# A change to a kernel

A Trainium2 kernel in Tile. Each change is traced through the code before it is run; then its result is given, and at the end why.

## The inputs

From the reference program:

~~~python
D_MODEL = 1024
BATCH = 1
SEQ = 512
DEPTH = 2
RET_HEADS = 4
RET_DK = 128
RET_DV = 128
FOX_HEADS = 8
FOX_DH = 64
D_FF = 2816
CHUNK = 128
Q_BLOCK = 128
ROPE_BASE = 10000.0
EPS = 1e-6
RET_QK = RET_HEADS * RET_DK
RET_V = RET_HEADS * RET_DV
FOX_W = FOX_HEADS * FOX_DH
IN_SPLITS = (RET_QK, RET_QK, RET_V, RET_V, FOX_W, FOX_W, FOX_W, FOX_HEADS, D_MODEL, D_MODEL)
IN_COLS = sum(IN_SPLITS)
BLOCK = 128
NORM_EPS = 1e-6
SWA_WINDOW = 128
SWA_HEADS = 4
SWA_KV_HEADS = 2
SWA_HEAD_DIM = 64
CONV_WIDTH = 256
CONV_K = 3
MLA_HEADS = 4
MLA_Q_RANK = 256
MLA_KV_RANK = 128
MLA_NOPE_DIM = 64
MLA_ROPE_DIM = 32
MLA_V_DIM = 64
ROPE_THETA = 10000.0
SB_HEADS = 4
SB_HEAD_DIM = 64
GROUP_WIDTH = 256
N_GROUPS = 4
D_MIX = GROUP_WIDTH * N_GROUPS
A_Q = SWA_HEADS * SWA_HEAD_DIM
A_KV = SWA_KV_HEADS * SWA_HEAD_DIM
SB_W = SB_HEADS * SB_HEAD_DIM
D_IN = int(sum(IN_SIZES))
SPLIT_IDX = [int(v) for v in np.cumsum(IN_SIZES)[:-1]]
_drawn_inputs = setup_inputs
def setup_inputs(seed=0):
    out = dict(first_inputs(seed))
    for name, value in second_inputs(seed + 1).items():
        if name != "x":
            out[name + "_2"] = value
    return out
def setup_inputs(seed=0):
    import zlib
    import numpy as np
    out = dict(_drawn_inputs(seed))
    spreads = {}
    factors = {'ret_norm': 3.362,
     'norm_ffn2': 2.733,
     'attn_sinks_2': 8.0,
     'conv_b_2': 8.0,
     'mla_q_norm_2': 5.922,
     'mla_kv_norm_2': 3.596}
    for name, (base, spread) in spreads.items():
        noise = np.random.default_rng([zlib.crc32(name.encode()), seed]).standard_normal(out[name].shape)
        drawn = base * np.exp(spread * noise) if base else spread * noise
        out[name] = __import__('jax').numpy.asarray(drawn.astype(out[name].dtype))
    for name, factor in factors.items():
        out[name] = (out[name] * factor).astype(out[name].dtype)
    return out
~~~

## The kernel

This version passes the check below. Parts that the changes do not touch are left out, as marked.

~~~python
from contextlib import ExitStack
from itertools import islice
import numpy as np
import concourse.bass as bass
import concourse.tile as tile
from concourse import mybir
from concourse._compat import with_exitstack
F32 = mybir.dt.float32
F32R = mybir.dt.float32r
I32 = mybir.dt.int32
AF = mybir.ActivationFunctionType
ALU = mybir.AluOpType
AX = mybir.AxisListType
PSUM = bass.MemoryType.PSUM
P = 128
S = 512
D = 1024
NK = 8
NF = 22
EPS = 1e-6
NEG = -1.0e30
SMALL = {}
def _small_layout():
    off = 0
    def add(name, n):
        nonlocal off
        SMALL[name] = (off, n)
        off += n
# ... lines 29 to 45 left out
N_SMALL = _small_layout()
CST = {"ident": (0, 128), "T": (128, 512), "caus": (640, 128), "swa": (768, 256),
       "sadd": (1024, 128), "tri": (1152, 128), "smul": (1280, 128), "negones": (1408, 128)}
N_CST = 1536
WC = 1056
HALVES = (slice(0, 256), slice(256, 512))
WB = 4
def weave(main, fill, ratio):
    acc = 0.0
    for _ in main:
        acc += ratio
        while acc >= 1.0:
            acc -= 1.0
            if next(fill, None) is None:
                acc = -1e9
    drain(fill)
def drain(gen):
    for _ in gen:
        pass
def ahead(gens):
    gens = [iter(g) for g in gens]
    for i, g in enumerate(gens):
        if i == 0:
            next(g)
            yield 1
        for n, _ in enumerate(g):
            if n == 3 and i + 1 < len(gens):
                next(gens[i + 1])
            yield 1
def chain(*gens):
    for g in gens:
        yield from g
class Order:
    def __init__(self, tc, engine):
        self.tc, self.engine, self.last = tc, engine, None
    def __enter__(self):
        self.start = len(self.tc.nc.cur_bb.bb.instructions)
    def __exit__(self, *exc):
        for i in self.tc.nc.cur_bb.bb.instructions[self.start:]:
            if i.engine == self.engine:
                if self.last is not None:
                    self.tc.add_manual_dep(i, self.last.name, mybir.DependencyInfo(mybir.DependencyClass.NoSync, mybir.DependencyReason.DATA),
                                           reason="order")
                self.last = i
        return False
class Net:
    def __init__(self, ctx, tc, a):
# ... lines 93 to 95 left out
        self.cp = en(tc.tile_pool(name="const", bufs=1))
        self.xp = en(tc.tile_pool(name="xp", bufs=1))
        self.xgp = en(tc.tile_pool(name="xgp", bufs=16))
        self.wr = en(tc.tile_pool(name="wr", bufs=3))
        self.wh = en(tc.tile_pool(name="wh", bufs=WB))
        self.wl = en(tc.tile_pool(name="wl", bufs=WB))
        self.tp = en(tc.tile_pool(name="tp", bufs=6))
        self.rp = en(tc.tile_pool(name="rp", bufs=1))
        self.sp = en(tc.tile_pool(name="sp", bufs=2))
        self.ps = en(tc.tile_pool(name="ps", bufs=4, space=PSUM))
        cp = self.cp
        self.small = cp.tile([P, N_SMALL], F32, name="small")
        nc.scalar.dma_start(out=self.small, in_=a["small"])
        self.x = [self.xp.tile([P, S], F32, name=f"x{k}", tag=f"x{k}") for k in range(NK)]
        self.onesf = cp.tile([P, P], F32, name="onesf")
        nc.vector.memset(self.onesf, 1.0)
        self.one = self.onesf[:, 0:1]
    def constants(self):
        nc, cp, a = self.nc, self.cp, self.a
        self.identf = cp.tile([P, P], F32, name="identf")
        nc.sync.dma_start(out=self.identf, in_=a["cst"][:, 0:128])
        self.smul = cp.tile([P, P], F32, name="smul")
        o = CST["smul"][0]
        nc.sync.dma_start(out=self.smul, in_=a["cst"][:, o:o + 128])
        self.r = {}
        for nm in ("ident", "T", "caus", "swa", "sadd", "tri", "negones"):
            o, n = CST[nm]
            raw = self.t(name="craw")
            nc.sync.dma_start(out=raw[:, :n], in_=a["cst"][:, o:o + n])
            t = cp.tile([P, n], F32R, name=f"r_{nm}")
            nc.scalar.copy(t, raw[:, :n])
            self.r[nm] = t
    def t(self, name="t"):
        return self.tp.tile([P, S], F32, tag="t", name=name)
    PS_BUFS = {"mm": 3, "s": 2, "tp": 2, "pv": 1}
    def pst(self, tag, name="ps"):
        return self.ps.tile([P, S], F32, tag=tag, bufs=self.PS_BUFS[tag], name=name)
    def mmps(self):
        return self.pst("mm", "mmps")
    def col(self, name, i):
        o, _ = SMALL[name]
        return self.small[:, o + i:o + i + 1]
    def cols(self, name):
        o, n = SMALL[name]
        return self.small[:, o:o + n]
    def weights(self, src, n=1024):
        nc = self.nc
        raw = self.wr.tile([P, WC], F32, tag="raw", name="wraw")
        nc.sync.dma_start(out=raw[:, :n], in_=src)
        m = n // 2
        halves = []
        for i in range(2):
            r = raw[:, i * m:i * m + m]
            hi = self.wh.tile([P, WC // 2], F32R, tag="hi", name="whi")[:, :m]
            nc.scalar.copy(hi, r)
            lo = self.wl.tile([P, WC // 2], F32R, tag="lo", name="wlo")[:, :m]
            nc.vector.tensor_tensor(out=lo, in0=r, in1=hi.bitcast(F32), op=ALU.subtract)
            halves.append((hi, lo))
        def get(c, w):
            hi, lo = halves[c // m]
            c %= m
            return hi[:, c:c + w], lo[:, c:c + w]
        return get
    def acc(self, out, items, start=True, stop=True):
        mm = self.nc.tensor.matmul
        n = len(items)
        for i, (lh, ll, rh, rl) in enumerate(items):
            mm(out, lhsT=lh, rhs=rh, start=start and i == 0, stop=False)
            mm(out, lhsT=lh, rhs=rl, start=False, stop=False)
            mm(out, lhsT=ll, rhs=rh, start=False, stop=stop and i == n - 1)
    def split(self, hi, lo, src):
        self.nc.scalar.copy(hi, src)
        self.nc.vector.tensor_tensor(out=lo, in0=src, in1=hi.bitcast(F32), op=ALU.subtract)
    def split_scaled(self, hi, lo, src, scale):
        self.nc.scalar.activation(hi, src, AF.Copy, scale=scale)
        self.nc.vector.scalar_tensor_tensor(out=lo, in0=src, scalar=scale, in1=hi.bitcast(F32),
                                            op0=ALU.mult, op1=ALU.subtract)
    def rsqrt(self, out, ms, n):
        nc = self.nc
        y = self.sp.tile([P, 16], F32, tag="ny", name="ny")[:, :n]
        b = self.sp.tile([P, 16], F32, tag="nb", name="nb")[:, :n]
# ... lines 177 to 179 left out
        nc.vector.tensor_tensor(out=b, in0=b, in1=ms, op=ALU.mult)
        p = self.sp.tile([P, 16], F32, tag="np", name="np")[:, :n]
        nc.vector.tensor_scalar(out=p, in0=b, scalar1=0.375, scalar2=-1.25, op0=ALU.mult, op1=ALU.add)
        nc.vector.tensor_tensor(out=p, in0=p, in1=b, op=ALU.mult)
        nc.vector.scalar_tensor_tensor(out=y, in0=p, scalar=1.875, in1=y, op0=ALU.add, op1=ALU.mult)
        nc.vector.tensor_tensor(out=b, in0=y, in1=y, op=ALU.mult)
        nc.vector.scalar_tensor_tensor(out=b, in0=b, scalar=-0.5, in1=ms, op0=ALU.mult, op1=ALU.mult)
        nc.vector.scalar_tensor_tensor(out=out, in0=b, scalar=1.5, in1=y, op0=ALU.add, op1=ALU.mult)
    def colsum(self, out, *sqs):
        for i, sq in enumerate(sqs):
            n = sq.shape[-1] // 128
            for j in range(n):
                self.nc.tensor.matmul(out[:, j:j + 1], lhsT=sq[:, 128 * j:128 * j + 128], rhs=self.one,
                                      start=i == 0 and j == 0, stop=i == len(sqs) - 1 and j == n - 1)
    def bcast(self, out_ps, r):
        for j in range(r.shape[-1]):
            self.nc.tensor.transpose(out_ps[:, 128 * j:128 * j + 128], r[:, j:j + 1].to_broadcast([P, P]), self.identf)
    def smallcol(self, tag, n=4):
        return self.sp.tile([P, n], F32, tag=tag, name=tag)
    def norm_begin(self):
        self.xg = []
        self.sq = None
        self.sq2 = None
    def norm_half(self, k, gain, c):
        nc = self.nc
        if c.start == 0:
            self.xg.append(tuple(self.xgp.tile([P, S], F32R, tag="xg", name=n) for n in ("xh", "xl")))
        hi, lo = self.xg[k]
        self.split_scaled(hi[:, c], lo[:, c], self.x[k][:, c], gain)
        if k == 0:
            nc.scalar.activation(self.sq[:, c], self.x[k][:, c], AF.Square)
        else:
            q = self.t("sq")[:, c]
            nc.scalar.activation(q, self.x[k][:, c], AF.Square)
            nc.gpsimd.tensor_tensor(out=self.sq[:, c], in0=self.sq[:, c], in1=q, op=ALU.add)
    def norm_tile(self, k, gain, second=None):
        hi = self.xgp.tile([P, S], F32R, tag="xg", name="xh")
        lo = self.xgp.tile([P, S], F32R, tag="xg", name="xl")
        self.split_scaled(hi, lo, self.x[k], gain)
        self.xg.append((hi, lo))
        self.sq = self.add_square(self.sq, self.x[k])
        if second is not None:
            self.sq2 = self.add_square(self.sq2, self.x[k], scale=second)
    def add_square(self, acc, src, scale=1.0):
        nc = self.nc
        if acc is None:
            acc = self.t("sqa")
            nc.scalar.activation(acc, src, AF.Square, scale=scale)
            return acc
        q = self.t("sq")
        nc.scalar.activation(q, src, AF.Square, scale=scale)
        nc.gpsimd.tensor_tensor(out=acc, in0=acc, in1=q, op=ALU.add)
        return acc
    def rs_from(self, sq, width, tag, times=None, cs=None):
        nc = self.nc
        if cs is None:
            cs = self.pst("tp", "cs")
        sqs = sq if isinstance(sq, list) else [sq]
        n = sqs[0].shape[-1] // 128
        self.colsum(cs, *sqs)
        ms = self.smallcol("ms")[:, :n]
        nc.vector.tensor_scalar(out=ms, in0=cs[:, 0:n], scalar1=1.0 / width, scalar2=EPS, op0=ALU.mult, op1=ALU.add)
        r = self.smallcol(tag)[:, :n]
        self.rsqrt(r, ms, n)
        if times is not None:
            nc.vector.tensor_scalar(out=r, in0=r, scalar1=times, scalar2=None, op0=ALU.mult)
        return r
    def bc_sbuf(self, r, tag="rsb", pool=None, tile_of=None, bank="pv"):
        b = self.pst(bank, "bc")
        self.bcast(b, r)
        t = tile_of() if tile_of else (pool or self.rp).tile([P, S], F32, tag=tag, name=tag)
        self.nc.scalar.copy(t, b)
        return t
    def norm_end(self):
        self.rs = self.rs_from(self.sq, D, "rs")
        self.rsb = self.bc_sbuf(self.rs)
    def items(self, w, xs, base=0):
        return [w(base + 128 * k, 128) + xs[k] for k in range(len(xs))]
    def proj(self, src, xs=None, w=None):
        w = w or self.weights(src)
        ps = self.mmps()
        self.acc(ps, self.items(w, xs or self.xg))
        return ps
    def ffn(self, w_in, w_out, next_gain, last=False, first=False):
        nc = self.nc
        with self.tc.tile_pool(name="ffn", bufs=1) as up:
            us = []
            w0 = None
            if first:
                self.norm_begin()
                for k in range(NK):
                    nc.sync.dma_start(out=self.x[k], in_=self.a["xT"][k])
                    if k == 0:
                        w0 = self.weights(w_in[0])
                for k in range(NK):
                    self.norm_tile(k, self.col("nf10", k))
            xg = self.xg
            for i in range(NF):
                pa = self.proj(w_in[2 * i], xg, w0 if i == 0 else None)
                pb = self.proj(w_in[2 * i + 1], xg)
                if i == 0:
                    if first:
# ... lines 282 to 287 left out
                t2 = self.t("t2")
                nc.vector.tensor_tensor(out=t2, in0=pb, in1=rsb, op=ALU.mult)
                nc.vector.tensor_tensor(out=t2, in0=t1, in1=t2, op=ALU.mult)
                hi = up.tile([P, S], F32R, tag="u", bufs=2 * NF, name="uh")
                lo = up.tile([P, S], F32R, tag="u", bufs=2 * NF, name="ul")
                self.split(hi, lo, t2)
                us.append((hi, lo))
            if last:
                self.norm2_begin()
            else:
                self.norm_begin()
            n = 0
            for m in range(8):
                ps = self.mmps()
                for k in range(NF):
                    if n % 8 == 0:
                        wt = self.weights(w_out[n // 8])
                    self.acc(ps, [wt(128 * (n % 8), 128) + us[k]], start=k == 0, stop=k == NF - 1)
                    n += 1
                nc.vector.scalar_tensor_tensor(out=self.x[m], in0=ps, scalar=0.5, in1=self.x[m], op0=ALU.mult, op1=ALU.add)
                if last:
                    self.norm_tile(m, self.gfp[:, m:m + 1], self.col("nfin", m))
                else:
                    self.norm_tile(m, next_gain(m))
    def scale_rows(self, t, r, on_act):
        if on_act:
            self.nc.scalar.activation(t, t, AF.Copy, scale=r)
        else:
            self.nc.vector.tensor_scalar(out=t, in0=t, scalar1=r, scalar2=None, op0=ALU.mult)
    def softmax(self, ps, t, scale, bias=None):
        nc = self.nc
        mx = self.sp.tile([P, 1], F32, tag="mx", bufs=4, name="mx")
        if bias is not None:
            nc.vector.tensor_tensor_reduce(out=t, in0=ps, in1=bias, scale=1.0, scalar=-3.0e38, op0=ALU.add, op1=ALU.max, accum_out=mx)
            src = t
        else:
            nc.vector.tensor_reduce(out=mx, in_=ps, axis=AX.X, op=ALU.max)
            src = ps
        sm = self.sp.tile([P, 1], F32, tag="sm", bufs=4, name="sm")
        nc.vector.tensor_scalar(out=mx, in0=mx, scalar1=-scale, scalar2=None, op0=ALU.mult)
        nc.scalar.activation(t, src, AF.Exp, bias=mx, scale=scale, accum_out=sm)
        nc.vector.reciprocal(out=sm, in_=sm)
        self.scale_rows(t, sm, bias is None)
    def causal_pair(self, q_of, k_of, v_of, scale, bias, prob, ptile, evac):
        nc = self.nc
        mm = nc.tensor.matmul
        T = {}
        def place(e, i):
            key, o = ((("a", e), 0), (("m",), 256 * e), (("a", e), 128), (("b", e), 0))[i]
            if key not in T:
                T[key] = prob()
            return T[key][:, o:o + 128 * (i + 1)]
        def logits(i):
            n = 128 * (i + 1)
            sc = [self.pst("s", "sc")[:, :n] for _ in range(2)]
            ops = []
            for e in range(2):
                (qh, ql), (kh, kl) = q_of(e, slice(128 * i, n)), k_of(e, n)
                ops.append([(qh, kh), (qh, kl), (ql, kh)])
            for s3 in range(3):
                for e in range(2):
                    mm(sc[e], lhsT=ops[e][s3][0], rhs=ops[e][s3][1], start=s3 == 0, stop=False)
            for e in range(2):
                mm(sc[e][:, n - 128:n], lhsT=self.r["ident"], rhs=self.r["caus"], start=False, stop=True)
            for e in range(2):
                self.softmax(sc[e], place(e, i), scale, None if bias is None else bias[e][:, :n])
        def bank(kb, half, pv):
            qs = [i for i in (2 * half, 2 * half + 1) if i >= kb]
            w = 128 * len(qs)
            tp = self.pst("tp", "ptp")[:, :2 * w]
            for e in range(2):
                for n, i in enumerate(qs):
# ... lines 360 to 376 left out
    def mix(self, l, next_gain):
        nc, a = self.nc, self.a
        xg = self.xg
        w = a["mix_w"][l]
        C = {"rq": 0, "rk": 4, "rg": 8, "fq": 12, "fk": 16, "gr": 20, "gf": 28}
        with self.tc.tile_pool(name="mix", bufs=1) as mp:
            BUFS = {"A": 10, "c": 2, "v": 8, "qk": 10, "pt": 8, "raw": 8, "gt": 4}
            def mt(tag, dt=F32R, name=None):
                return mp.tile([P, S], dt, tag=tag, bufs=BUFS[tag], name=name or tag)
            def tok(src, n, banks, tts):
                ws = [self.weights(src[c][:, :4 * n], 4 * n) for c in range(2)]
                for tt in tts:
                    for k in range(NK):
                        sl = slice(128 * tt, 128 * tt + 128)
                        self.acc(banks[tt], [(xg[k][0][:, sl], xg[k][1][:, sl]) + ws[k // 4](n * (k % 4), n)],
                                 start=k == 0, stop=k == NK - 1)
            def v_evac(res, banks, half, rs):
                for tt in range(4):
                    c = slice(256 * half, 256 * half + 256)
                    self.split_scaled(res[tt][0][:, c], res[tt][1][:, c], banks[tt][:, 0:256], rs[:, tt:tt + 1])
            def pair_banks():
                b = [self.mmps(), self.mmps()]
                return [b[tt // 2][:, 256 * (tt % 2):256 * (tt % 2) + 256] for tt in range(4)]
# ... lines 400 to 405 left out
            z = self.sp.tile([P, 4, 8], F32, tag="ffz", name="ffz")
            e = self.sp.tile([P, 4, 8], F32, tag="ffe", name="ffe")
# ... lines 408 to 423 left out
            T = self.r["T"]
# ... lines 425 to 437 left out
            rcs = self.sp.tile([P, 16], F32, tag="rcs", name="rcs")
# ... lines 439 to 480 left out
            def ret_gate(h):
                ps = self.proj(w[C["rg"] + h], xg)
                g = self.t("g")
                nc.vector.tensor_tensor(out=g, in0=ps, in1=rsb, op=ALU.mult)
                th = self.t("th")
                nc.scalar.activation(th, g, AF.Tanh, scale=0.5)
                nc.vector.scalar_tensor_tensor(out=g, in0=th, scalar=1.0, in1=g, op0=ALU.add, op1=ALU.mult)
                nc.vector.scalar_tensor_tensor(out=raw[h], in0=raw[h], scalar=self.col(f"rn{l}", h), in1=g, op0=ALU.mult, op1=ALU.mult)
                yield 1
            def ret_norm():
                rr = self.smallcol("rr", 16)
                self.rsqrt(rr, rcs, 16)
                nc.vector.tensor_scalar(out=rr, in0=rr, scalar1=0.5, scalar2=None, op0=ALU.mult)
                for h in range(4):
                    b = self.pst("tp", "rbc")
                    self.bcast(b, rr[:, 4 * h:4 * h + 4])
                    nc.vector.tensor_tensor(out=raw[h], in0=raw[h], in1=b, op=ALU.mult)
                yield 1
            fv = []
            def fv_proj(half):
                if not fv:
                    fv.extend((mt("v"), mt("v")) for _ in range(4))
                fb = pair_banks()
                tok(a["mix_v"][l][2 + half], 256, fb, range(4))
                yield 1
                v_evac(fv, fb, half, rs)
                yield 1
            fqk = {}
            def fox_proj(p):
                r2 = fqk[p] = []
                for nm in ("fq", "fk"):
                    ps = self.proj(w[C[nm] + p], xg)
                    t = self.t("fqk")
                    nc.vector.tensor_tensor(out=t, in0=ps, in1=rsb, op=ALU.mult)
                    hi, lo = mt("qk"), mt("qk")
                    self.split(hi, lo, t)
                    r2.append((hi, lo))
                    yield 1
            yt = {}
            def fox_attn(p):
# ... lines 521 to 532 left out
                def rows(e):
                    return slice(64 * e, 64 * e + 64)
                def evac(half, pv):
                    for e in range(2):
                        nc.scalar.copy(yt[p][rows(e), 256 * half:256 * half + 256], pv[rows(e), 256 * e:256 * e + 256])
# ... lines 538 to 542 left out
            gates = {}
            def gate(nm, m, tile_of):
                ps = self.proj(w[C[nm] + m], xg)
                g = tile_of()
                nc.vector.tensor_tensor(out=g, in0=ps, in1=rsb, op=ALU.mult)
                nc.scalar.activation(g, g, AF.Tanh, scale=0.5)
                gates[nm, m] = g
                yield 1
# ... lines 551 to 607 left out
    def trig(self, cos, sin, ang):
        nc = self.nc
        nc.scalar.activation(cos, ang, AF.Abs)
        nc.vector.tensor_scalar(out=cos, in0=cos, scalar1=-1.0, scalar2=float(np.pi / 2), op0=ALU.mult, op1=ALU.add)
        nc.scalar.activation(cos, cos, AF.Sin)
        nc.scalar.activation(sin, ang, AF.Sin)
    def rope_tables(self, hp):
        nc, a = self.nc, self.a
        frq = hp.tile([P, 18], F32, name="frq")
# ... lines 617 to 619 left out
        self.cosq = hp.tile([P, S], F32, name="cosq")
        self.sinq = hp.tile([P, S], F32, name="sinq")
# ... lines 622 to 624 left out
        self.reduce_angle(ang, lambda dt, n: self.tp.tile([P, S], dt, tag="t", name=n))
        self.trig(self.cosq, self.sinq, ang)
        nc.vector.tensor_scalar(out=self.sinq, in0=self.sinq, scalar1=frq[:, 17:18], scalar2=None, op0=ALU.mult)
        pc = hp.tile([P, 4], I32, name="pc")
        nc.sync.dma_start(out=pc, in_=a["posc"])
        pf = hp.tile([P, 4], F32, name="pf")
        nc.vector.tensor_copy(pf, pc)
        self.cosk = hp.tile([P, 4, 16], F32, name="cosk")
        self.sink = hp.tile([P, 4, 16], F32, name="sink")
        nc.vector.tensor_tensor(out=self.sink, in0=pf.unsqueeze(2).to_broadcast([P, 4, 16]),
                                in1=frq[:, 0:16].unsqueeze(1).to_broadcast([P, 4, 16]), op=ALU.mult)
        self.reduce_angle(self.sink, lambda dt, n: self.tp.tile([P, S], dt, tag="t", name=n)[:, :64].rearrange("p (j c) -> p j c", j=4))
        self.trig(self.cosk, self.sink, self.sink)
    def hybrid(self, l, hp, rbp, out):
        nc, a = self.nc, self.a
        xg = self.xg
        w = a["hyb_w"][l]
        ident = self.r["ident"]
        mm = nc.tensor.matmul
        C = {"cq": 0, "ckv": 2, "aq": 3, "ak": 5, "dq": 6, "dk": 8, "bb": 10, "bc": 12, "bx": 14, "gate": 16}
        BUFS = {"qk": 13, "v": 10, "y": 8, "pt": 4, "pr": 8}
        def ht(tag, dt=F32R, name=None):
            return hp.tile([P, S], dt, tag=tag, bufs=BUFS[tag], name=name or tag)
# ... lines 648 to 728 left out
        def gate(i):
            ps = self.proj(w[C["gate"] + i], xg)
            g = self.t("g")
            nc.vector.tensor_tensor(out=g, in0=ps, in1=rsb, op=ALU.mult)
            th = self.t("th")
            tanhs.append(nc.scalar.activation(th, g, AF.Tanh, scale=0.5))
            y[i] = ht("y", F32)
            nc.vector.scalar_tensor_tensor(out=y[i], in0=th, scalar=1.0, in1=g, op0=ALU.add, op1=ALU.mult)
            yield 1
        zs = {}
        def residual_norm():
            rs0b = self.bc_sbuf(rs0, "rsb2", rbp)
            yield 1
            for m in range(NK):
                self.tc.keep_in_program_order(nc.vector.scalar_tensor_tensor(
                    out=self.x[m], in0=self.x[m], scalar=self.col("nfin", m), in1=rs0b, op0=ALU.mult, op1=ALU.mult))
                yield 1
        def group(gi, ts, bank="tp"):
            sqs = []
            for t in ts:
                q = self.t("gsq")
                nc.scalar.activation(q, t, AF.Square)
                sqs.append(q)
            gated(gi, ts)
            b = self.pst(bank, "gbc")
            r = self.rs_from(sqs, 256, "gr", 0.5, b)
            yield 1
            self.bcast(b, r)
            for i in (2 * gi, 2 * gi + 1):
                nc.vector.tensor_tensor(out=y[i], in0=y[i], in1=b, op=ALU.mult)
            yield 1
        def gated(gi, ts):
            for i, t in enumerate(ts):
                i += 2 * gi
                nc.vector.scalar_tensor_tensor(out=y[i], in0=t, scalar=self.col(f"ngrp{l}", i), in1=y[i], op0=ALU.mult, op1=ALU.mult)
        def operand(gi, tag):
            for i in (2 * gi, 2 * gi + 1):
                zs[i] = ht(tag, F32R, "zh"), ht(tag, F32R, "zl")
                self.split(*zs[i], y[i])
            yield 1
        def scaled(src, scale):
            ps = self.proj(src, xg)
            t = self.t("pq")
            if scale == 1.0:
                nc.vector.tensor_tensor(out=t, in0=ps, in1=rsb, op=ALU.mult)
            else:
                nc.vector.scalar_tensor_tensor(out=t, in0=ps, scalar=scale, in1=rsb, op0=ALU.mult, op1=ALU.mult)
            hi, lo = ht("qk"), ht("qk")
            self.split(hi, lo, t)
            return hi, lo
# ... lines 779 to 783 left out
        def swa():
            ya = hp.tile([P, 2, S], F32, tag="dq0", bufs=1, name="ya")
            for i in range(4):
# ... lines 787 to 790 left out
                for g in range(2):
# ... lines 792 to 799 left out
                    mx = self.sp.tile([P, 2], F32, tag="amx", bufs=4, name="amx")
                    sm = self.sp.tile([P, 2], F32, tag="asm", bufs=4, name="asm")
                    es = self.sp.tile([P, 2], F32, tag="aes", bufs=4, name="aes")
# ... lines 803 to 860 left out
        def mla_rope():
            ps = self.mmps()
            self.acc(ps, [mla["uq"](384 * k + 256, 128) + cq[k] for k in range(2)])
            t, sw = self.t("mr"), self.t("msw")
            nc.vector.tensor_tensor(out=t, in0=ps, in1=rqb, op=ALU.mult)
            nc.vector.stream_shuffle(out=sw, in_=t, mask=swap)
            nc.vector.tensor_tensor(out=sw, in0=sw, in1=self.sinq, op=ALU.mult)
            nc.vector.tensor_tensor(out=t, in0=t, in1=self.cosq, op=ALU.mult)
            nc.vector.tensor_tensor(out=t, in0=t, in1=sw, op=ALU.add)
            mla["r"] = t
            yield 1
        def mla_query(p):
            ps = self.mmps()
            self.acc(ps, [mla["uq"](384 * k + 128 * p, 128) + cq[k] for k in range(2)])
            for e in range(2):
                h = 2 * p + e
                t = self.t("mq")
                nc.vector.tensor_tensor(out=t[0:64], in0=ps[64 * e:64 * e + 64], in1=rqb[64 * e:64 * e + 64], op=ALU.mult)
                nc.scalar.copy(t[64:96], mla["r"][32 * h:32 * h + 32])
                qh, ql = ht("qk"), ht("qk")
                self.split(qh[0:96], ql[0:96], t[0:96])
                mla["q", h] = qh, ql
            yield 1
        yc = []
        def mla_attn(p):
            yt = ht("v", F32, "yc")
            yc.append(yt)
            def rows(e):
                return slice(64 * e, 64 * e + 64)
            def evac(half, pv):
                for e in range(2):
                    nc.scalar.copy(yt[rows(e), 256 * half:256 * half + 256], pv[rows(e), 256 * e:256 * e + 256])
            def v_of(kb):
                c = 256 * (kb % 2) + 128 * p
                hi, lo = mla["v"][kb // 2]
                return hi[:, c:c + 128], lo[:, c:c + 128]
            yield from self.causal_pair(
                lambda e, q: tuple(v[0:96, q] for v in mla["q", 2 * p + e]),
                lambda e, n: tuple(v[0:96, :n] for v in mla["k", 2 * p + e]),
                v_of, 96.0 ** -0.5, None, lambda: ht("pr", F32), lambda: ht("pt"), evac)
        dqk = {}
        qpad = []
        def stick_pad():
            for i in range(2):
                v = hp.tile([P, 2, S], F32R, tag=f"dq{i}", bufs=1, name="dq")
                for e in range(2):
                    nc.gpsimd.memset(v[64 - 64 * e:128 - 64 * e, e].bitcast(F32), 0.0)
                qpad.append(v)
        def steps(src, evac):
            wt = self.weights(src)
            yield 1
            ps = self.mmps()
            for k in range(NK):
                self.acc(ps, [wt(128 * k, 128) + xg[k]], start=k == 0, stop=k == NK - 1)
                if k < NK - 1:
                    yield 1
            evac(ps)
            yield 1
        def stick_key(p):
            def evac(ps):
                t = self.t("pq")
                nc.vector.tensor_tensor(out=t, in0=ps, in1=rsb, op=ALU.mult)
                dqk["k", p] = ht("qk"), ht("qk")
                self.split(*dqk["k", p], t)
            return steps(w[C["dk"] + p], evac)
        def stick_query(p):
            def evac(ps):
                t = dqk["q", p] = self.t("pq")
                nc.vector.scalar_tensor_tensor(out=t, in0=ps, scalar=0.125, in1=rsb, op0=ALU.mult, op1=ALU.mult)
            return steps(w[C["dq"] + p], evac)
        def stick_pads(p):
            for e in range(2):
                bs = slice(64 * e, 64 * e + 64)
                self.split(qpad[0][bs, e], qpad[1][bs, e], dqk["q", p][bs])
            yield 1
        yd = [None, None]
        nl, zs_, pvs, hl = {}, {}, {}, {}
        def both(t, w):
            return t.rearrange("p (e c) -> p e c", e=2)[:, :, 256 - w:]
        def width(half, kb):
            return 128 * (2 * half + 2 - max(2 * half, kb))
        def stick_logits(u):
            p, half, kb = u
            w_ = width(half, kb)
            q0 = max(2 * half, kb)
            qs, ks = slice(128 * q0, 128 * q0 + w_), slice(128 * kb, 128 * kb + 128)
            z = zs_[u] = self.pst(("s", "tp")[len(zs_) % 2], "dz")
            z3 = both(z, w_)
            (qh, ql), (kh, kl) = qpad, dqk["k", p]
            for i, (lh, r) in enumerate(((kh, qh), (kh, ql), (kl, qh))):
                mm(z3, lhsT=lh[:, ks], rhs=r[:, :, qs], start=i == 0, stop=i == 2 and kb < 2 * half)
            if kb >= 2 * half:
                mm(z3[:, :, 0:128], lhsT=ident, rhs=self.r["sadd"].unsqueeze(1).to_broadcast([P, 2, P]), start=False, stop=True)
            t = hp.tile([P, S], F32, tag="lk", bufs=2, name="lk")
            t3 = both(t, w_)
            nc.scalar.activation(t3, z3, AF.Abs)
            table(nc.scalar.activation(t3, t3, AF.Exp, scale=-1.0))
            table(nc.scalar.activation(t3, t3, AF.Ln, bias=self.one))
            nc.vector.scalar_tensor_tensor(out=t3, in0=z3, scalar=0.0, in1=t3, op0=ALU.max, op1=ALU.add)
            nl[u] = ht("pr"), ht("pr")
            self.split(both(nl[u][0], w_), both(nl[u][1], w_), t3)
        def stick_probs(u):
# ... lines 963 to 966 left out
            top = kb == 2 * half + 1
            for i, v in enumerate(nl[u]):
                mm(z3, lhsT=self.r["tri"], rhs=both(v, w_), start=False, stop=top and i == 1, skip_group_check=True)
            for k2 in range(kb + 1, 2 * half + 2):
                w2 = width(half, k2)
                for i, v in enumerate(nl[p, half, k2]):
                    mm(both(z, w2), lhsT=self.r["negones"], rhs=both(v, w2), start=False, stop=k2 == 2 * half + 1 and i == 1,
                       skip_group_check=True)
            t = self.t("sa")
            t3 = both(t, w_)
            table(nc.scalar.activation(t3, z3, AF.Exp))
            hl[u] = both(ht("pt"), w_), both(ht("pt"), w_)
            self.split(*hl[u], t3)
        def stick_values(u):
            p, half, kb = u
            if yd[p] is None:
                yd[p] = ht("v", F32, "yd")
            c = 256 * (kb % 2) + 128 * p
            vh, vl = dv[kb // 2][0][:, c:c + 128], dv[kb // 2][1][:, c:c + 128]
            top = kb == 2 * half + 1
            if top:
                pvs[p, half] = self.pst("pv", "dpv")
            pv = pvs[p, half]
            p3 = both(pv, width(half, kb))
            h3, l3 = hl[u]
            if kb == 2 * half:
                mm(p3[:, :, 0:128], lhsT=vh, rhs=h3[:, :, 0:128], start=False, stop=False)
                mm(p3[:, :, 128:], lhsT=vh, rhs=h3[:, :, 128:], start=False, stop=False)
            else:
                mm(p3, lhsT=vh, rhs=h3, start=top, stop=False)
            mm(p3, lhsT=vh, rhs=l3, start=False, stop=False)
            mm(p3, lhsT=vl, rhs=h3, start=False, stop=kb == 0)
            if kb == 0:
                for e in range(2):
                    bs = slice(64 * e, 64 * e + 64)
                    nc.scalar.copy(yd[p][bs, 256 * half:256 * half + 256], pv[bs, 256 * e:256 * e + 256])
        def stick(fills, hooks):
            units = [(p, half, kb) for p in range(2) for half, kb in ((0, 1), (0, 0), (1, 3), (1, 2), (1, 1), (1, 0))]
            order = Order(self.tc, mybir.EngineType.PE)
            n = len(units)
            for i in range(n + 2):
                for g in hooks.get(i, ()):
                    drain(g)
                for stage in range(3):
                    with order:
                        if stage == 0 and i < n:
                            stick_logits(units[i])
                        if stage == 1 and 2 <= i:
                            stick_values(units[i - 2])
                        if stage == 2 and 1 <= i <= n:
                            stick_probs(units[i - 1])
                    with order:
                        for _ in range(fills[i][stage]):
                            next(fill, None)
                if i == n // 2 - 1:
                    with order:
                        for _ in range(99):
                            if ("q", 1) in dqk:
                                break
                            next(fill)
                    drain(stick_pads(1))
        H1 = 10
        FS = [(1, 1, 1)] * 6 + [(2, 2, 2)] * 4 + [(1, 1, 1)] * 4
        yb = []
        def conv(i):
            u, t = self.t("cu"), ht("v", F32, "yb")
            cw = [self.col(f"cw{l}", 2 * j + i) for j in range(3)]
            def one(ps):
                nc.vector.tensor_tensor(out=u, in0=ps, in1=rsb, op=ALU.mult)
                nc.vector.tensor_tensor(out=u, in0=u, in1=rsb, op=ALU.mult)
            def two(ps):
                nc.vector.tensor_tensor(out=u, in0=ps, in1=u, op=ALU.mult)
                nc.vector.tensor_scalar(out=t, in0=u, scalar1=cw[2], scalar2=None, op0=ALU.mult)
                nc.vector.scalar_tensor_tensor(out=t[:, 1:], in0=u[:, :511], scalar=cw[1], in1=t[:, 1:], op0=ALU.mult, op1=ALU.add)
                nc.vector.scalar_tensor_tensor(out=t[:, 2:], in0=u[:, :510], scalar=cw[0], in1=t[:, 2:], op0=ALU.mult, op1=ALU.add)
            def three(ps):
                nc.vector.tensor_tensor(out=u, in0=ps, in1=rsb, op=ALU.mult)
                nc.vector.scalar_tensor_tensor(out=t, in0=t, scalar=self.col(f"cb{l}", i), in1=u, op0=ALU.add, op1=ALU.mult)
                yb.append(t)
            return ahead([steps(w[C[nm] + i], f) for nm, f in (("bc", one), ("bx", two), ("bb", three))])
        pre = []
        def set_table():
            with ExitStack() as st:
                for i in tanhs:
                    st.enter_context(self.tc.issue_after(i.ins))
                pre.append(nc.scalar.preload_act_table_set("natural_log_exp_and_others"))
            yield 1
        def table(i):
            self.tc.add_manual_dep(i.ins, pre[0].ins.name, mybir.DependencyInfo(mybir.DependencyClass.NoSync, mybir.DependencyReason.DATA),
                                   reason="table set")
        rn = residual_norm() if l == 0 else iter(())
        rn0 = [islice(rn, 1)] if l == 0 else []
        drain(chain(gate(0), gate(1)))
        weave(swa(), chain(mla_values(), mla_rope(), mla_query(0), mla_query(1), gate(4), gate(5), gate(6), gate(7), gate(2), gate(3), *rn0), 0.6)
        drain(set_table())
        stick_pad()
        weave(mla_attn(0), chain(stick_key(0), stick_query(0), stick_pads(0)), 2.0)
        weave(mla_attn(1), conv(0), 3.0)
        os_, outs, wts = {}, {}, {}
        early = (0, 1, 4, 5, 2, 3)
        def out_tile(m):
            os_[m] = ht("y", F32, "o")
        def out_early(m):
            wts[m] = self.weights(a["hyb_out"][l][m])
            yield 1
            outs[m] = self.mmps()
            for n, k in enumerate(early):
                self.acc(outs[m], [wts[m](128 * k, 128) + zs[k]], start=n == 0, stop=n == 5)
                yield 1
        def out_square(m, c):
            q = ht("v", F32, "sq")[:, c]
            nc.scalar.activation(q, os_[m][:, c], AF.Square)
            return q
        fill = chain(ahead([stick_key(1), stick_query(1), conv(1)]), ahead([out_early(0), out_early(1)]))
        hooks = {}
        if l == 0:
            for i in range(2, 10):
                hooks[i] = [islice(rn, 1)]
        for i, g in ((2, group(2, yc, "mm")), (3, operand(0, "qk")), (4, operand(2, "qk")), (H1, group(1, yb, "mm")), (H1, operand(1, "v"))):
            hooks.setdefault(i, []).append(g)
        stick(FS, hooks)
        drain(fill)
        sqs = []
        for t in yd:
            q = self.t("gsq")
            nc.scalar.activation(q, t, AF.Square)
            sqs.append(q)
        gated(3, yd)
        drain(operand(3, "pr"))
        out2 = {}
        for m in range(2):
            out2[m] = self.pst("s", "wo2")
            self.acc(out2[m], [wts[m](128 * k, 128) + zs[k] for k in (6, 7)])
        r = self.rs_from(sqs, 256, "gr", 0.5)
        b = self.bc_sbuf(r, tile_of=lambda: ht("pt", F32, "gb"))
        for i in (6, 7):
            nc.vector.tensor_tensor(out=y[i], in0=y[i], in1=b, op=ALU.mult)
        drain(operand(3, "pr"))
        sq = None
        for m in range(6):
            out_tile(m)
            if m < 2:
                nc.vector.tensor_tensor(out=os_[m], in0=out2[m], in1=b, op=ALU.mult)
                nc.vector.tensor_tensor(out=os_[m], in0=outs[m], in1=os_[m], op=ALU.add)
            else:
                wt = self.weights(a["hyb_out"][l][m])
                ps = self.mmps()
                self.acc(ps, [wt(128 * k, 128) + zs[k] for k in early + (6, 7)])
                nc.scalar.copy(os_[m], ps)
            q = out_square(m, slice(0, S))
            if sq is None:
                sq = q
            else:
                nc.gpsimd.tensor_tensor(out=sq, in0=sq, in1=q, op=ALU.add)
        wts = [self.weights(a["hyb_out"][l][m]) for m in (6, 7)]
        out_tile(6)
        out_tile(7)
        if l == 0:
            self.norm_begin()
            self.sq = ht("v", F32, "sqh")
        pin = self.tc.keep_in_program_order
        def project(c, sqs):
            sqs.append(sq[:, c])
            for m in (6, 7):
                ps = self.mmps()[:, 0:256]
                self.acc(ps, [wts[m - 6](128 * k, 128) + tuple(v[:, c] for v in zs[k]) for k in range(8)])
                nc.scalar.copy(os_[m][:, c], ps)
                sqs.append(out_square(m, c))
                yield 1
        def residual(c, sqs):
            pb = self.pst("pv", "pb")[:, 0:256]
            self.bcast(pb, self.rs_from(sqs, D, "rsp"))
            yield 1
            for k in range(NK):
                o, x = os_[k][:, c], self.x[k][:, c]
                pin(nc.vector.scalar_tensor_tensor(out=o, in0=o, scalar=self.col(f"npost{l}", k), in1=pb, op0=ALU.mult, op1=ALU.mult))
                pin(nc.vector.tensor_tensor(out=x, in0=x, in1=o, op=ALU.add))
                if l == 0:
                    self.norm_half(k, self.col("npre1", k), c)
                else:
                    nc.sync.dma_start(out=out[k][:, c], in_=x)
                yield 1
        first_sqs, second_sqs = [], []
        drain(project(HALVES[0], first_sqs))
        drain(project(HALVES[1], second_sqs))
        drain(residual(HALVES[0], first_sqs))
        drain(residual(HALVES[1], second_sqs))
    def norm2_begin(self):
        nc = self.nc
        self.norm_begin()
        self.gfp = self.cp.tile([P, 8], F32, name="gfp")
        nc.vector.tensor_tensor(out=self.gfp, in0=self.cols("nfin"), in1=self.cols("npre0"), op=ALU.mult)
@with_exitstack
def tile_kernel(ctx: ExitStack, tc: tile.TileContext, a: dict, out: bass.AP):
    net = Net(ctx, tc, a)
    for l in range(2):
        net.ffn(a["ffn1_in"][l], a["ffn1_out"][l], lambda k: net.col(f"nmx{l}", k), first=l == 0)
        net.mix(l, lambda k: net.col(f"nf2{l}", k))
        net.ffn(a["ffn2_in"][l], a["ffn2_out"][l], lambda k: net.col("nf11", k), last=l == 1)
    with tc.tile_pool(name="hyb", bufs=1) as hp, tc.tile_pool(name="rbp", bufs=2) as rbp:
        net.rope_tables(hp)
        for l in range(2):
            net.hybrid(l, hp, rbp, out)
def _pack(w):
    *b, k, m = w.shape
    w = w.reshape(*b, k // P, P, m // P, P)
    n = len(b)
    return np.ascontiguousarray(w.transpose(*range(n), n + 2, n + 1, n, n + 3)).reshape(*b, m // P, P, k)
def _pack_ffn_in(w):
    p = _pack(w)
    f = p.shape[1] // 2
    return np.ascontiguousarray(np.stack([p[:, :f], p[:, f:]], axis=2)).reshape(p.shape)
def _pack_ffn_out(w):
    p = _pack(w).reshape(2, 8, P, NF, P).transpose(0, 1, 3, 2, 4).reshape(2, NF, 8, P, P)
    return np.ascontiguousarray(p.transpose(0, 1, 3, 2, 4)).reshape(2, NF, P, 1024)
def _rope_table():
    half = 64
    inv = np.power(10000.0, -np.arange(0, 128, 2).astype(np.float64) / 128).astype(np.float32)
    ang = (np.arange(S, dtype=np.float32)[None, :] * inv[:, None]).astype(np.float64)
    c, s = np.cos(ang), np.sin(ang)
    return np.stack([np.concatenate([c, c]), np.concatenate([-s, s])]).astype(np.float32)
def _decay_table():
    lg = np.log1p(-np.exp2(-5.0 - np.arange(4.0)))
    d = np.arange(S)[None, :] - np.arange(P)[:, None]
    return np.stack([np.where(d >= 0, np.exp(g * np.maximum(d, 0)), 0.0) * 128.0 ** -0.5 for g in lg]).astype(np.float32)
# ... lines 1192 to 1194 left out
    def put(name, v):
        o, n = CST[name]
        c[:, o:o + n] = v
# ... lines 1198 to 1208 left out
def _layout(inp):
    f = {k: np.asarray(v) for k, v in inp.items()}
    a = {}
    a["xT"] = np.ascontiguousarray(f["x"][0].T).reshape(NK, P, S)
    a["ffn1_in"] = _pack_ffn_in(f["w_ffn1_in"])
    a["ffn1_out"] = _pack_ffn_out(f["w_ffn1_out"])
# ... lines 1215 to 1217 left out
    o = np.cumsum([0, 512, 512, 512, 512, 512, 512, 512, 8, 1024, 1024])
    part = {n: w[:, :, o[i]:o[i + 1]] for i, n in enumerate(("rq", "rk", "rv", "rg", "fq", "fk", "fv", "ff", "gr", "gf"))}
    a["mix_w"] = np.concatenate([_pack(part[n]) for n in ("rq", "rk", "rg", "fq", "fk", "gr", "gf")], axis=1)
    mv = np.zeros((2, 4, 2, P, WC), np.float32)
    ffk = part["ff"].reshape(2, 2, 4, P, 8).transpose(0, 1, 3, 2, 4)
    for i, n in enumerate(("rv", "fv")):
        v = part[n].reshape(2, 2, 4, P, 2, 256).transpose(0, 4, 1, 3, 2, 5)
        for h in range(2):
            if i == 0 and h == 0:
                mv[:, 0] = np.concatenate([v[:, 0], ffk], -1).reshape(2, 2, P, WC)
            else:
                mv[:, 2 * i + h, :, :, :1024] = v[:, h].reshape(2, 2, P, 1024)
    a["mix_v"] = mv
# ... lines 1231 to 1235 left out
    def put(name, v):
        o, n = SMALL[name]
        sm[:, o:o + n] = v
    def colsof(v):
        return v.reshape(-1, P).T
    for l in range(2):
        put(f"nf1{l}", colsof(f["norm_ffn1"][l]))
        put(f"nmx{l}", colsof(f["norm_mix"][l]))
        put(f"nf2{l}", colsof(f["norm_ffn2"][l]))
        put(f"rn{l}", colsof(f["ret_norm"][l]))
        put(f"bf{l}", f["b_forget"][l][None, :])
    put("nfin", colsof(f["norm_final"]))
    order = np.concatenate([np.arange(64) + 64 * h for h in (0, 2, 1, 3)])
    full = np.concatenate([order, np.arange(256, 1024)])
    for l in range(2):
# ... lines 1251 to 1253 left out
        put(f"ngrp{l}", colsof(f["group_norm_2"][l][full]))
        put(f"npost{l}", colsof(f["norm_post_2"][l]))
        put(f"cw{l}", colsof(f["conv_w_2"][l].reshape(-1)))
        put(f"cb{l}", colsof(f["conv_b_2"][l]))
        put(f"snk{l}", f["attn_sinks_2"][l][None, :])
    w = f["w_in_2"]
    names = ("aq", "ak", "av", "bb", "bc", "bx", "cq", "ckv", "kr", "dq", "dk", "dv", "gate")
    o = np.cumsum([0, 256, 128, 128, 256, 256, 256, 256, 128, 32, 256, 256, 256, 1024])
    part = {n: w[:, :, o[i]:o[i + 1]] for i, n in enumerate(names)}
    part["aq"] = part["aq"][:, :, order]
    part["gate"] = part["gate"][:, :, full]
    a["hyb_w"] = np.concatenate([_pack(part[n]) for n in ("cq", "ckv", "aq", "ak", "dq", "dk", "bb", "bc", "bx", "gate")], axis=1)
    kvd = np.concatenate([part["av"], part["dv"], part["kr"]], axis=2)
    a["hyb_kvd"] = kvd.reshape(2, 4, 2, P, 416).transpose(0, 1, 3, 2, 4).reshape(2, 4, P, 832)
# ... lines 1268 to 1271 left out
    a["hyb_ukv"] = kv.transpose(0, 1, 3, 2, 4).reshape(2, P, 512)
    a["hyb_out"] = _pack(f["w_out_2"][:, full])
    pos = f["positions_2"].reshape(S)
    a["posb"] = np.broadcast_to(pos, (P, S))
# ... lines 1276 to 1279 left out
    frq[:, 16] = np.tile(fr, 8)
    frq[:, 17] = np.tile(np.repeat([-1.0, 1.0], 16), 4)
# ... lines 1282 to 1285 left out
_OUT = ((NK, P, S), "float32")
def kernel(**inputs):
# ... lines 1288 to 1291 left out
    for name, v in _layout(inputs).items():
        v = np.ascontiguousarray(v)
        arrays[f"in_{name}_dram"] = v
        aps[name] = nc.dram_tensor(f"in_{name}_dram", v.shape, mybir.dt.from_np(v.dtype), kind="ExternalInput").ap()
    out = nc.dram_tensor("out_0_dram", _OUT[0], mybir.dt.from_np(np.dtype(_OUT[1])), kind="ExternalOutput").ap()
# ... lines 1297 to 1302 left out
~~~

## The check

Each version is built for the chip and then run in the instruction-level simulator with its race detector on. The run must end, and the outputs must be finite and agree with the reference within bounds. A version can fail by a data race, a semaphore race, a deadlock, NaN or inf, wrong values, a read of memory that it has not written, or a refusal by the build. The simulator fills memory that was never written with NaN and refuses most reads of bytes that still belong to an earlier tile. Tile gives a tile its slot at its first write; tiles of one tag take their slots in the order in which the code first writes them, while other ready work may be reordered; a deadlock over slots is found when the kernel is built.

## Change 1, to the kernel above

~~~diff
--- before.py
+++ after.py
@@ -204,14 +204,17 @@
         nc = self.nc
         if c.start == 0:
             self.xg.append(tuple(self.xgp.tile([P, S], F32R, tag="xg", name=n) for n in ("xh", "xl")))
-        hi, lo = self.xg[k]
-        self.split_scaled(hi[:, c], lo[:, c], self.x[k][:, c], gain)
+        nc.scalar.activation(self.xg[k][0][:, c], self.x[k][:, c], AF.Copy, scale=gain)
         if k == 0:
             nc.scalar.activation(self.sq[:, c], self.x[k][:, c], AF.Square)
         else:
             q = self.t("sq")[:, c]
             nc.scalar.activation(q, self.x[k][:, c], AF.Square)
             nc.gpsimd.tensor_tensor(out=self.sq[:, c], in0=self.sq[:, c], in1=q, op=ALU.add)
+    def norm_half_low(self, k, gain, c):
+        hi, lo = self.xg[k]
+        return self.nc.vector.scalar_tensor_tensor(out=lo[:, c], in0=self.x[k][:, c], scalar=gain, in1=hi[:, c].bitcast(F32),
+                                                   op0=ALU.mult, op1=ALU.subtract)
     def norm_tile(self, k, gain, second=None):
         hi = self.xgp.tile([P, S], F32R, tag="xg", name="xh")
         lo = self.xgp.tile([P, S], F32R, tag="xg", name="xl")
@@ -1026,7 +1029,7 @@
                             next(fill)
                     drain(stick_pads(1))
         H1 = 10
-        FS = [(1, 1, 1)] * 6 + [(2, 2, 2)] * 4 + [(1, 1, 1)] * 4
+        FS = [(1, 1, 1)] * 6 + [(2, 2, 2)] * 4 + [(1, 2, 1)] * 2 + [(1, 1, 0)] * 2
         yb = []
         def conv(i):
             u, t = self.t("cu"), ht("v", F32, "yb")
@@ -1061,27 +1064,28 @@
         drain(set_table())
         stick_pad()
         weave(mla_attn(0), chain(stick_key(0), stick_query(0), stick_pads(0)), 2.0)
-        weave(mla_attn(1), conv(0), 3.0)
+        weave(mla_attn(1), conv(0), 2.5)
         os_, outs, wts = {}, {}, {}
         early = (0, 1, 4, 5, 2, 3)
         def out_tile(m):
             os_[m] = ht("y", F32, "o")
-        def out_early(m):
-            wts[m] = self.weights(a["hyb_out"][l][m])
-            yield 1
-            outs[m] = self.mmps()
-            for n, k in enumerate(early):
-                self.acc(outs[m], [wts[m](128 * k, 128) + zs[k]], start=n == 0, stop=n == 5)
-                yield 1
+        def out_early():
+            for m in range(2):
+                wts[m] = self.weights(a["hyb_out"][l][m])
+            yield 1
+            for n, ks in enumerate(((0, 1, 4, 5), (2, 3))):
+                for m in range(2):
+                    if n == 0:
+                        outs[m] = self.mmps()
+                    for k in ks:
+                        self.acc(outs[m], [wts[m](128 * k, 128) + zs[k]], start=k == 0, stop=k == 3)
+                        yield 1
         def out_square(m, c):
             q = ht("v", F32, "sq")[:, c]
             nc.scalar.activation(q, os_[m][:, c], AF.Square)
             return q
-        fill = chain(ahead([stick_key(1), stick_query(1), conv(1)]), ahead([out_early(0), out_early(1)]))
+        fill = ahead([stick_key(1), stick_query(1), conv(1), out_early()])
         hooks = {}
-        if l == 0:
-            for i in range(2, 10):
-                hooks[i] = [islice(rn, 1)]
         for i, g in ((2, group(2, yc, "mm")), (3, operand(0, "qk")), (4, operand(2, "qk")), (H1, group(1, yb, "mm")), (H1, operand(1, "v"))):
             hooks.setdefault(i, []).append(g)
         stick(FS, hooks)
@@ -1097,8 +1101,10 @@
         for m in range(2):
             out2[m] = self.pst("s", "wo2")
             self.acc(out2[m], [wts[m](128 * k, 128) + zs[k] for k in (6, 7)])
-        r = self.rs_from(sqs, 256, "gr", 0.5)
-        b = self.bc_sbuf(r, tile_of=lambda: ht("pt", F32, "gb"))
+        bp = self.pst("pv", "gb")
+        self.bcast(bp, self.rs_from(sqs, 256, "gr", 0.5, bp))
+        b = ht("pt", F32, "gb")
+        nc.scalar.copy(b, bp)
         for i in (6, 7):
             nc.vector.tensor_tensor(out=y[i], in0=y[i], in1=b, op=ALU.mult)
         drain(operand(3, "pr"))
@@ -1110,9 +1116,10 @@
                 nc.vector.tensor_tensor(out=os_[m], in0=outs[m], in1=os_[m], op=ALU.add)
             else:
                 wt = self.weights(a["hyb_out"][l][m])
-                ps = self.mmps()
+                ps = self.pst("tp" if m < 4 else "mm", "wo")
                 self.acc(ps, [wt(128 * k, 128) + zs[k] for k in early + (6, 7)])
                 nc.scalar.copy(os_[m], ps)
+                drain(islice(rn, 2))
             q = out_square(m, slice(0, S))
             if sq is None:
                 sq = q
@@ -1137,14 +1144,21 @@
             pb = self.pst("pv", "pb")[:, 0:256]
             self.bcast(pb, self.rs_from(sqs, D, "rsp"))
             yield 1
-            for k in range(NK):
-                o, x = os_[k][:, c], self.x[k][:, c]
-                pin(nc.vector.scalar_tensor_tensor(out=o, in0=o, scalar=self.col(f"npost{l}", k), in1=pb, op0=ALU.mult, op1=ALU.mult))
-                pin(nc.vector.tensor_tensor(out=x, in0=x, in1=o, op=ALU.add))
-                if l == 0:
-                    self.norm_half(k, self.col("npre1", k), c)
-                else:
-                    nc.sync.dma_start(out=out[k][:, c], in_=x)
+            for n in range(NK + 2):
+                if n < NK:
+                    o = os_[n][:, c]
+                    pin(nc.vector.scalar_tensor_tensor(out=o, in0=o, scalar=self.col(f"npost{l}", n), in1=pb, op0=ALU.mult, op1=ALU.mult))
+                if 1 <= n <= NK:
+                    k = n - 1
+                    x = self.x[k][:, c]
+                    pin(nc.vector.tensor_tensor(out=x, in0=x, in1=os_[k][:, c], op=ALU.add))
+                    if l == 0:
+                        self.norm_half(k, self.col("npre1", k), c)
+                    else:
+                        nc.sync.dma_start(out=out[k][:, c], in_=x)
+                if l == 0 and n >= 2:
+                    k = n - 2
+                    pin(self.norm_half_low(k, self.col("npre1", k), c))
                 yield 1
         first_sqs, second_sqs = [], []
         drain(project(HALVES[0], first_sqs))
~~~

### Trace

1. The hunks, in the diff's order.
- `norm_half` keeps only the ACT write of `xg[k][0][:, c]`. New `norm_half_low` writes `xg[k][1][:, c]` on DVE (tag "xg", 16 slots).
- `FS`: the last four triples become two `(1, 2, 1)` and two `(1, 1, 0)`.
- The weave ratio of `mla_attn(1)` with `conv(0)` goes from 3.0 to 2.5.
- `out_early` becomes one generator. It loads both output weights before its first yield (tags "raw", "hi", "lo"), then runs k = 0, 1, 4, 5 for both m, then 2, 3 (tag "mm").
- `fill` becomes one `ahead` over four generators.
- The hooks that stepped `rn` at i = 2..9 go; `drain(islice(rn, 2))` appears in the loop over m.
- The group 3 scale uses one "pv" bank `bp` for the column sum and the broadcast, then a copy into a "pt" tile.
- Output tiles m = 2, 3 use tag "tp" in place of "mm".
- `residual` is staggered over `range(NK + 2)`.

2. `norm_half_low`. Trips at l = 0: n = 0 scales `os_[0]`. n = 1 scales `os_[1]`, adds into x[0] and writes hi[0]. n = 2 adds x[1], writes hi[1] and writes lo[0]. n = 8 handles x[7] and lo[6]; n = 9 handles lo[7]. Each lo half reads x[k] and hi[k] after both were written one trip earlier. `self.xg[k]` exists because `norm_half` appended it at trip k+1. The last reads of the old 16 "xg" tiles are projections traced before `residual`, so the new first writes (hi0, hi1, lo0, ...) get slots. The operands are the SBUF ones that `split_scaled` used, and `pin` receives the returned instruction. This closes.

3. `FS`. There are 12 units, so i runs 0..13 and needs 14 triples: 6 + 4 + 2 + 2 = 14. The sum is 18 + 24 + 8 + 4 = 54, as before. No index runs out.

4. Ratio 2.5. `weave` ends with `drain(fill)`, so `conv(0)` completes whatever the ratio is, and `yb[0]` exists before `stick`.

5. The yields of the new `fill`. `steps` yields once after `self.weights(src)`, seven times for k = 0..6, and once after `evac`: nine in all. `ahead` takes the first with `next`, so `stick_key(1)` gives 1 + 8 = 9. `stick_query(1)` was primed at n == 3 of the key and gives 8, for a total of 17. `conv(1)` is an inner `ahead` of three `steps`; its first yield is taken by priming, which leaves 8 + 8 + 8 = 24, for a total of 41. Slot 42 of `FS` is the last one of i = 9, and it is the first matmul step of `out_early`. At `H1 = 10`, `group(1, yb, "mm")` therefore finds both entries of `yb`. Eight steps for k in (0, 1, 4, 5) lie before any use of `zs[2]`, seven of them from i = 10 on, after the hook. Python raises no KeyError, as `zs[0]`, `zs[1]`, `zs[4]`, `zs[5]` come from hooks 3 and 4.

6. When are the weights of `out_early` loaded? The outer `ahead` holds `if n == 3 and i + 1 < len(gens): next(gens[i + 1])`, where n counts the yields of `conv(1)` after priming. Outer n = 3 falls inside the "bc" pass, not at the end of `conv(1)`. The inner `ahead` reaches its own n = 3 on the same step and primes "bx" first, then yields; then the outer one primes `out_early`. That single `next` runs `for m in range(2): wts[m] = self.weights(...)`, two loads. The inner priming of "bb" comes at inner n = 3 of "bx", which is outer n = 8 + 3 = 11.
So the loads in code order are: bc, bx, wo0, wo1, bb.

7. Slots of tag "hi". `WB = 4` and `self.wh` has `bufs=WB`. Each `weights` call writes two halves of 512 columns, with m = 1024 // 2. The sequence is:
- bc_0, bc_1, bx_0, bx_1: four slots full.
- wo0_0, wo0_1: take the slots of bc once its matmuls k = 0..3 and 4..7 are done. Those are ready work, so this proceeds.
- wo1_0, wo1_1: take the slots of bx once its eight groups are done. They need `xg` and an "mm" bank; this proceeds too.
- bb_0: needs one of wo0_0, wo0_1, wo1_0, wo1_1 released.
Tag "lo" in `self.wl` has the same four slots and the same order.

8. Can any of those four be released before bb_0 is written? `get` maps column 128 * k to half `c // 512`. Halves wo0_0 and wo1_0 serve k = 0, 1, 2, 3. Their last reads are `self.acc(outs[m], [wts[m](128 * k, 128) + zs[k]], ...)` with k = 2, 3. Halves wo0_1 and wo1_1 serve k = 4, 5, 6, 7, and k = 6, 7 are read by `self.acc(out2[m], ...)` after `stick` has ended.
`zs[2]` and `zs[3]` come from `operand(1, "v")`, which splits `y[2]` and `y[3]`. Those are scaled in `group(1, yb, "mm")`, which reads `yb[1]`. `yb[1]` is written in `three(ps)`, whose `ps` is the product with the "bb" weights.
The chain is: copy into bb_0 waits for a release of wo*_0; that release waits for the matmuls of k = 2, 3; those wait for `zs[2]` and `zs[3]`; those wait for `yb[1]`; that waits for the bb matmuls; those wait for bb_0. This is a cycle.
The other pair does not open it. The k = 6, 7 matmuls need `zs[6]`, `zs[7]` from `yd`, and within `stick` the `Order` on PE puts the bb matmuls ahead of the last stick units that finish `yd[1]`.

9. Could the loads of wo0 and wo1 be deferred behind bb? Tiles of one tag take their slots in the order in which the code first writes them, so bb_0 cannot overtake. Before the change, `chain(ahead([... conv(1)]), ahead([out_early(0), out_early(1)]))` loaded wo0 only after `conv(1)` was exhausted, and no weight load came between wo1 and the last reads of both. That explains why four slots sufficed there.

10. Remaining places. `rn` has 1 + 8 yields: `rn0` takes one, and m = 2..5 takes 2 × 4 = 8, before `residual` adds into x. At l = 1 `rn` is `iter(())`. `bp`: `colsum` writes columns 0..3, `ms` reads them, and the transposes then overwrite the bank after that read, the form `group` already uses with `b`. The accumulation of `outs[m]` starts at k == 0 and stops at k == 3, and each m holds its own "mm" bank; with both open, the third "mm" bank serves the group-1 sum and broadcast. Tag "tp" has two banks for m = 2, 3, which the copies release.

11. Weighing. Steps 2 to 5 and 10 show nothing that fails. The cycle of steps 7 and 8 is present on every schedule and in layer 0 already, because it follows from code order and four slots. It is met while slots are assigned at the build, before any value could be wrong. The forecast is a deadlock over the slots of tags "hi" and "lo".

Verdict before the run: it deadlocks (chance of passing: 4 in 100).

### Result

The version deadlocked.

~~~text
DeadlockException: Deadlock detected!
Tile dq_22847 (needed by I-22848, InstMemset from kernel.py::910) is waiting for a slot of tag 'dq1' of pool 'hyb' (bufs=1); all of that tag's slots are held by dq_19697.
Tile whi_20675 (needed by I-20676, InstTensorCopy from kernel.py::150) is waiting for a slot of tag 'hi' of pool 'wh' (bufs=4); all of that tag's slots are held by whi_20587, whi_20591, whi_20597, whi_20601.
Tile wraw_21109 (needed by I-21110, InstDMACopy from kernel.py::144) is waiting for a slot of tag 'raw' of pool 'wr' (bufs=3); all of that tag's slots are held by wraw_20673, wraw_21025, wraw_21067.
If the tiles on a line above must be live at the same time, raise bufs= for their tag or give some of them another tag.
  line 1311, in kernel: with tile.TileContext(nc, schedule_with_timeline_sim=True) as tc:
~~~

## Trying a fix

Steps 6 to 8 found this fault. whi_20675, fed from wraw_20673, is bb_0; whi_20587, whi_20591, whi_20597 and whi_20601 are the halves of wo0 and wo1, filling bufs=4. The repair must put both output loads behind the bb load; the `fill` line sets that order.

~~~diff
--- before.py
+++ after.py
@@ -1085,5 +1085,5 @@
             nc.scalar.activation(q, os_[m][:, c], AF.Square)
             return q
-        fill = ahead([stick_key(1), stick_query(1), conv(1), out_early()])
+        fill = chain(ahead([stick_key(1), stick_query(1), conv(1)]), out_early())
         hooks = {}
         for i, g in ((2, group(2, yc, "mm")), (3, operand(0, "qk")), (4, operand(2, "qk")), (H1, group(1, yb, "mm")), (H1, operand(1, "v"))):
~~~

The bb halves now precede wo0 and wo1, which reuse the bx and bb slots after matmuls that need no output weight. The first 41 fill steps finish `conv(1)`, step 42 loads both output weights, and 12 matmul steps fill the remaining slots of the 54. The first eight avoid `zs[2]` and `zs[3]`. Three "mm" banks suffice. The remaining risk is a fault the deadlock hid in the staggered `residual` or the shared `bp` bank; both traced clean. Chance of passing: 88 in 100.

The patched version passed the check.

The pass confirms that moving the output loads behind "bb" removes the cycle; the patched version was not run on a chip. It cures the fault but gives up priming `out_early` during `conv(1)`. "The repair must put both output loads behind the bb load" is too strong: by the slot count, wo0 may stay ahead, since bb can reuse the bx halves. Loading `wts[1]` later inside `out_early` is thus another place to mend.

## Why change 1 failed

The rule comes from the check's text and from `WB = 4`: tiles of one tag take slots in the order of their first writes, so a load cannot overtake an earlier one, and at least one slot of its tag must come free without it. Before the change, the `chain` in `fill` kept the output loads out of `conv(1)`, so every conv load came first.

On a chip. The build stops while the instructions are being ordered, so no program exists and nothing reaches a chip.

The trace in hindsight. The forecast was right. Steps 6 to 8 decided it, and they hold. Step 9's answer, that bb_0 cannot overtake the output weights, is borne out by the deadlock. Step 11 expected tags "hi" and "lo"; the message lists "hi" but not "lo". The "raw" and "dq1" lines are likely consequences of the same cycle. The patched version passed with only the `fill` line altered, so the parts that step 10 cleared, among them `rn` and the "pv" bank, hold together with the rest of the change; no run tested them one by one.

To carry over. When a change nests or merges prefetching generators, write out the real order of the weight loads, counting which inner generator each priming falls in. Then check for each load that at least one slot of its tag comes free without waiting, directly or through a chain, for that very load.
